# A change to a kernel

A Trainium2 kernel in Tile. Each change is traced through the code before it is run; then its result is given, and at the end why.

## The inputs

From the reference program:

~~~python
D_MODEL = 2048
BATCH = 1
SEQ = 128
DEPTH = 2
DEC_BATCH = 1
DEC_SEQ = 128
PAST_LEN = 128
GRID_W = 64
CHUNK = 128
QBLOCK = 128
A_WIDTH = 1024
A_GROUPS = 8
A_GDIM = A_WIDTH // A_GROUPS
NA_HEADS = 16
NA_HEAD_DIM = 64
NA_WIDTH = NA_HEADS * NA_HEAD_DIM
NA_KH_MAX = 8
NA_KW = 16
D_FF = 4 * D_MODEL
ROPE_THETA = 10000.0
EPS = 1e-6
N_MOD = 6
IN_COLS = 2 * A_WIDTH + 3 * NA_WIDTH + 2 * D_MODEL
SPLITS = [int(s) for s in np.cumsum([A_WIDTH, A_WIDTH, NA_WIDTH, NA_WIDTH, NA_WIDTH, D_MODEL])]
kernel_name = 'hybrid_gmlp_natten_prefix_diffusion_step'
_first_inputs = setup_inputs
_narrow_inputs = setup_inputs
~~~

The reference program's inputs, by name, type and shape:

~~~text
x_prompt: float32 [1, 128, 2048]
x_sample: float32 [1, 128, 2048]
cache_ctx_k: float32 [1, 2, 16, 128, 64]
cache_ctx_v: float32 [1, 2, 16, 128, 64]
c: float32 [1, 2048]
c_ctx: float32 [2048]
w_mod: float32 [2, 2048, 12288]
b_mod: float32 [2, 12288]
g_pre_mix: float32 [2, 2048]
g_post_mix: float32 [2, 2048]
g_pre_ffn: float32 [2, 2048]
g_post_ffn: float32 [2, 2048]
w_in: float32 [2, 2048, 9216]
sgu_ln_g: float32 [2, 1024]
sgu_ln_b: float32 [2, 1024]
sgu_w: float32 [2, 8, 128, 128]
sgu_b: float32 [2, 8, 128]
na_rpb: float32 [2, 16, 15, 31]
w_pa: float32 [2, 1024, 2048]
w_pb: float32 [2, 1024, 2048]
w_out: float32 [2, 2048, 2048]
w_ff1: float32 [2, 2048, 8192]
w_ff2: float32 [2, 8192, 2048]
~~~

## The kernel

This version passes the check below. Parts that the changes do not touch are left out, as marked.

~~~python
import numpy as np
import concourse.bass as bass
import concourse.tile as tile
from concourse import mybir
from concourse.masks import make_identity
F32 = mybir.dt.float32
BF16 = mybir.dt.bfloat16
F32R = mybir.dt.float32r
U8 = mybir.dt.uint8
AF = mybir.ActivationFunctionType
OP = mybir.AluOpType
AX = mybir.AxisListType
D = 2048
T = 256
DEPTH = 2
EPS = 1e-6
NEG = -3.0e38
RAW_BUFS = 6
MOD_BUFS = 4
SPLIT_BUFS = 4
HELD = 10
RAW_HELD = 3
BUFS = 42
S2_BUFS = 6
LEAD = 7
START_MODS = [2, 2, 2, 2, 4, 4, 0]
MOD_QUADS = []
for _l in range(DEPTH):
    for _ms in ((1, 0), (2,), (4, 3), (5,)):
        MOD_QUADS += [(_l, _m, _q) for _q in range(4) for _m in _ms]
BG_LIMIT = 5.0
MOD_LIMIT = [2.0, 2.0, 2.0, 2.0]
START_SPLIT = 3
FINE_MODS = [0, 4, 4, 0, 0, 0, 0]
ENDS = [20, 33, 44, 48]
PE_QUADS = set(range(11)) | {12, 14, 16, 18, 38, 42}
FIN_LAG = 4
MOD_AGE = 4
START_BUFS = 6
PACE = [0.6, 0.92, 0.92, 0.92]
S_START = 60
S_STEP = 4
MOD_ON_PE = [n in PE_QUADS for n in range(48)]
LAST = [11, 4, 11, 4]
CHAIN_AT = (0, 1, 3, 4, 6, 7, 9, 11, 12)
AHEAD = [0] * 9 + [1, 2, 3, 4, 5, 6] + [6] * 6 + [7, 8, 9]
SWAP16 = [i ^ 16 for i in range(32)]
class Job:
    __slots__ = ("src", "raw", "group", "kh", "parts", "mod", "fine", "after")
    def __init__(self, src, group=None, kh=0, mod=None, fine=False):
        self.src, self.group, self.kh, self.mod, self.fine = src, group, kh, mod, fine
        self.raw = self.parts = None
        self.after = 0
class Group:
    __slots__ = ("n", "tok", "rhs", "post", "ps", "part", "acc")
    def __init__(self, n, rhs, post, tok=False):
        self.n, self.rhs, self.post, self.tok = n, rhs, post, tok
        self.ps = self.acc = None
        self.part = False
def _metered(load, key, fn, fixed, per_k):
    def call(out, *a, **k):
        n = 1
        for d in out.shape[1:]:
            n *= d
        load[key] += fixed + per_k * n / 1000.0
        return fn(out, *a, **k)
    return call
class _Meter:
    def __init__(self, load, eng):
        self.load, self.eng = load, eng
    def __getattr__(self, name):
        fast = name in ("tensor_scalar", "tensor_copy")
        return _metered(self.load, "dve", getattr(self.eng, name), 0.08, 0.55 if fast else 1.05)
def body(tc, io):
    nc = tc.nc
    pools = [
        tc.tile_pool(name="const", bufs=1),
        tc.tile_pool(name="u4", bufs=BUFS),
        tc.tile_pool(name="s2", bufs=S2_BUFS),
        tc.tile_pool(name="tiny", bufs=16),
        tc.tile_pool(name="psm", bufs=2, space=bass.MemoryType.PSUM),
        tc.tile_pool(name="psa", bufs=4, space=bass.MemoryType.PSUM),
        tc.tile_pool(name="psd", bufs=1, space=bass.MemoryType.DRAM),
# ... lines 84 to 87 left out
    def u4(dt=F32, name="u4"):
        return u4p.tile([128, 1024], dt, tag="u4", name=name)
    def s2(dt=F32):
        return s2p.tile([128, 512], dt, tag="s2", name="s2")
    def tiny(n):
        return tinyp.tile([128, 16], F32, tag="tiny", name="tiny")[:, :n]
    def aux():
        return psa.tile([128, 512], F32, tag="aux", name="aux")
    def v4(t, n=4):
        return t.rearrange("p (b t) -> p b t", b=n)
    def f(t):
        return t.bitcast(F32)
    load = dict(dve=0.0, act=0.0)
    act = _metered(load, "act", nc.scalar.activation, 0.2, 0.83)
    dve = _Meter(load, nc.vector)
    tt = dve.tensor_tensor
    X = {}
    def load_x(src):
        for c in range(4):
            X[c] = v4(u4())
            nc.sync.dma_start(X[c], src[:, 4 * c:4 * c + 4, :])
    cT = cst.tile([128, 16, 2], F32, name="cT")
    nc.sync.dma_start(cT, io["cT"])
    bmod = cst.tile([128, DEPTH, 6, 16], F32, name="bmod")
    gv = cst.tile([128, DEPTH, 4, 16], F32, name="gv")
    nc.sync.dma_start(bmod, io["bmod"])
    nc.sync.dma_start(gv, io["gv"])
    ropec = cst.tile([128, 2, 128], F32, name="ropec")
    cmask = cst.tile([128, 128], U8, name="cmask")
    csw = cst.tile([128, 16, 32], F32, name="csw")
    dve.memset(csw, 0.0)
    act(csw[:, :, 0:2], cT, AF.Silu)
    sbc = cst.tile([128, 2, D], F32, name="sbc")
    c2 = sbc[:, 0, :32]
    nc.sync.dma_start(c2, io["c2"].rearrange("g (p f) -> (g p) f", f=32))
    act(c2, c2, AF.Silu)
    ident = cst.tile([128, 128], F32, name="ident")
    make_identity(nc, ident)
    ones = cst.tile([128, 128], F32, name="ones")
    dve.memset(ones, 1.0)
    epsb = cst.tile([128, 1], F32, name="epsb")
    dve.memset(epsb, EPS)
    neg = cst.tile([128, 1], F32, name="neg")
    dve.memset(neg, NEG)
    sd = psd.tile([2, D], F32, name="sd")
    mv = cst.tile([128, DEPTH, 6, 16, 2], F32, name="mv")
    junk = cst.tile([128, 1024], BF16, name="junk")
    dump = cst.tile([128, 512], BF16, name="dump")
    gd = psd.tile([DEPTH, 2, 2, D], F32, name="gd")
    ready = set()
    def mat(l, m, kt, g):
        assert (l, m, kt) in ready
        return mv[:, l, m, kt, g:g + 1]
    def derive(l, m, k0, nk):
        ready.update((l, m, k) for k in range(k0, k0 + nk))
        d = mv[:, l, m, k0:k0 + nk, :]
        if m in (1, 4):
            g = gv[:, l, 0 if m == 1 else 2, k0:k0 + nk]
            dve.scalar_tensor_tensor(d, d, 1.0, g[:, :, None].to_broadcast([128, nk, 2]), op0=OP.add, op1=OP.mult)
        elif m in (2, 5):
            g = gv[:, l, 1 if m == 2 else 3, k0:k0 + nk]
            tt(d, d, g[:, :, None].to_broadcast([128, nk, 2]), op=OP.mult)
    def mod_dot(job):
        l, m, q, k = job.mod
        if k == 0:
# ... lines 153 to 164 left out
    bg, bgm = [], []
    def pump(queue):
        if queue:
            try:
                next(queue[0])
            except StopIteration:
                queue.pop(0)
    def drain(queue):
        while queue:
            pump(queue)
    def mod_fin(l, m, k0, nb, accs_ps):
        accs = s2()[:, :128 * nb]
        act(accs, accs_ps[:, :128 * nb], AF.Copy)
        for _ in range(FIN_LAG):
# ... lines 179 to 187 left out
        tt(d, d, bm, op=OP.add)
        derive(l, m, k0, nb)
    def mod_mm(job):
        l, m, q, k = job.mod
        nk, k0, nb = (4, 4 * (k % 4), 2) if job.fine else (2, 2 * k, 4)
# ... lines 193 to 202 left out
    def mod_jobs(n):
        l, m, q = MOD_QUADS[n]
        return [Job(io["wm"][8 * n + k], mod=(l, m, q, k), fine=n < 2) for k in range(8)]
    def quad():
        return v4(u4(F32R)), v4(u4(F32R))
    def rms_cols(src):
        r = tiny(src.shape[1])
        act(r, src, AF.Sqrt, bias=epsb, scale=1.0 / D)
        dve.reciprocal(r, r)
        return r
    def spread(r):
        o = aux()
        for g in range(2):
            nc.tensor.transpose(o[:, 128 * g:128 * g + 128], r[:, g:g + 1].to_broadcast([128, 128]), ident)
        return o
    def fold(acc, sq, first):
        s = v4(sq)
        tt(s[:, 0:2, :], s[:, 0:2, :], s[:, 2:4, :], op=OP.add)
        if first:
            tt(acc, s[:, 0, :], s[:, 1, :], op=OP.add)
        else:
            tt(s[:, 0, :], s[:, 0, :], s[:, 1, :], op=OP.add)
            tt(acc, acc, s[:, 0, :], op=OP.add)
    def h_part(todo, tiles, r2, l, ma, mb, c, steps, flush):
        def finish():
            t, s = todo.pop(0)
            tt(low[:, s, :], t[:, s, :], f(high[:, s, :]), op=OP.subtract)
        t, (high, low) = tiles
        for b0, n in steps:
            s = slice(b0, b0 + n)
            if r2 is not None:
                tt(t[:, s, :], X[c][:, s, :], r2[:, None, :T].to_broadcast([128, n, T]), op=OP.mult)
            for b in range(b0, b0 + n):
                for g in range(2):
                    w = t[:, b, 128 * g:128 * g + 128]
                    sc, sh = mat(l, ma, 4 * c + b, g), mat(l, mb, 4 * c + b, g)
                    if g == 0 or n == 1:
                        dve.tensor_scalar(w, w, sc, sh, op0=OP.mult, op1=OP.add)
                    else:
                        act(w, w, AF.Identity, scale=sc, bias=sh)
            act(high[:, s, :], t[:, s, :], AF.Copy)
            todo.append((t, s))
            if len(todo) > 1:
                finish()
        while flush and todo:
            finish()
    def split(job):
        wh, wl = v4(u4(F32R, "wh"), 2), v4(u4(F32R, "wl"), 2)
        r = v4(job.raw, 2)
        act(wh, r, AF.Copy)
        tt(wl, r, f(wh), op=OP.subtract)
        job.parts = (wh, wl)
    def mm_half(job, gs=(0, 1)):
        G = job.group
        if G.ps is None:
            G.ps = psm.tile([128, 1024], F32, tag="mm", name="mm")
        wh, wl = job.parts
        n = (2 if job.kh < 2 else 4) if G.part else 2 * G.n
        for j in range(2):
            kt = 2 * job.kh + j
            hl = [h[:, kt % 4, :] for h in G.rhs[kt // 4]]
            first, last = kt % n == 0, kt % n == n - 1
            if G.tok:
                for g in gs:
                    o = G.ps[:, 512 * g:512 * g + 512]
                    hh, lo = (h[:, 128 * g:128 * g + 128] for h in hl)
                    nc.tensor.matmul(o, hh, wh[:, j, :], start=first, stop=False)
                    nc.tensor.matmul(o, hh, wl[:, j, :], start=False, stop=False)
                    nc.tensor.matmul(o, lo, wh[:, j, :], start=False, stop=last)
            else:
                hh, lo = hl
                for b in range(4):
                    o = G.ps[:, T * b:T * b + T]
                    s = slice(128 * b, 128 * b + 128)
                    kw = dict(skip_group_check=True)
                    nc.tensor.matmul(o, wh[:, j, s], hh, start=first and b % 2 == 0, stop=False, **kw)
                    nc.tensor.matmul(o, wh[:, j, s], lo, start=False, stop=False, **kw)
                    nc.tensor.matmul(o, wl[:, j, s], hh, start=False, stop=last, **kw)
    def gtiles(src, G):
        return [Job(src[k], G, k) for k in range(G.n)]
    def mixing(l, hs):
        S = {}
        st = S.setdefault
        pre, seq = [], []
        def open_layer():
            S["wsT"] = u4()
            nc.sync.dma_start(S["wsT"], io["wsT"][l])
            for n in ("lng", "lnb", "bs"):
                t = u4()
                nc.sync.dma_start(t, io[n][l:l + 1, :].to_broadcast([128, 1024]))
                S[n] = t
        def post_av(a):
            def post(ps, gs):
                if a == 0 and gs[0] == 0:
                    S["av"] = [u4(), u4()]
                for g in gs:
                    act(S["av"][g][:, 512 * a:512 * a + 512], ps[:, 512 * g:512 * g + 512], AF.Gelu_apprx_tanh)
            return post
        def post_au(a):
            def post(ps):
                t = u4()
                act(t, ps, AF.Gelu_apprx_tanh)
                st("u", []).append(t)
                if a == 0:
                    open_layer()
                else:
                    bg.append(sgu())
            return post
        def sgu():
# ... lines 312 to 322 left out
                dve.scalar_tensor_tensor(ag[:, 2:3], ag[:, 0:1], -1.0, ag[:, 3:4], op0=OP.mult, op1=OP.mult)
                yield
                act(a, a, AF.Identity, scale=ag[:, 3:4], bias=ag[:, 2:3])
                yield
                tt(a, a, S["lng"], op=OP.mult)
                yield
                tt(a, a, S["lnb"], op=OP.add)
                yield
            del S["lng"], S["lnb"]
            ws = v4(S["wsT"], 8)
            bs = v4(S["bs"], 8)
            ya = [quad() for _ in range(2)]
            for k in range(4):
                o = aux()
                for j in range(2):
                    for g in range(2):
                        gi = 2 * k + j
                        nc.tensor.matmul(o[:, T * j + 128 * g:T * j + 128 * g + 128],
                                         S["av"][g][:, 128 * gi:128 * gi + 128], ws[:, gi, :], start=True, stop=True)
                yield
                t = s2()
# ... lines 344 to 348 left out
                yield
                hi, lo = (h[:, 2 * (k % 2):2 * (k % 2) + 2, :] for h in ya[k // 2])
                act(hi, t, AF.Copy)
                yield
                tt(lo, t, f(hi), op=OP.subtract)
            for n in ("av", "u", "wsT", "bs"):
                del S[n]
            S["yav"] += ya
        S["yav"], S["ybv"], S["mg"] = [], [], 0
        def rope(ap):
            sh = v4(s2())
            dve.stream_shuffle(sh, ap, SWAP16)
            tt(ap, ap, ropec[:, 0:1, :].to_broadcast([128, 4, 128]), op=OP.mult)
            yield
            tt(sh, sh, ropec[:, 1:2, :].to_broadcast([128, 4, 128]), op=OP.mult)
            tt(ap, ap, sh, op=OP.add)
        def post_q(a):
            def post(ps):
                t = u4()
                act(t, ps, AF.Copy, scale=0.125)
                st("q", []).append(v4(t))
                bg.append(rope(v4(t)[:, :, 128:]))
            return post
        def post_k(a):
            def post(ps):
                p = v4(ps)
                if a == 0:
                    S["kp"] = u4()
                t = v4(u4())
                nc.sync.dma_start(t[:, :, 128:], io["ckT"][l][:, 4 * a:4 * a + 4, :])
                act(t[:, :, :128], p[:, :, 128:], AF.Copy)
                act(v4(S["kp"], 8)[:, 4 * a:4 * a + 4, :], p[:, :, :128], AF.Copy)
                st("kx", []).append(t)
                bg.append(rope(t[:, :, :128]))
                if a == 1:
                    nc.sync.dma_start(io["state_k"][l], S["kp"])
            return post
        def post_v(a):
            def post(ps, gs):
                if a == 0:
                    S["v"] = [u4(), u4()]
                    load_bias(0)
                    S["cv"] = u4()
                    nc.sync.dma_start(S["cv"], io["cv"][l])
                for g in range(2):
                    act(S["v"][g][:, 512 * a:512 * a + 512], ps[:, 512 * g:512 * g + 512], AF.Copy)
                if a == 1:
                    nc.sync.dma_start(io["state_v"][l], S["v"][0])
                    bg.append(attention())
            return post
        def load_bias(t):
            b = s2()
            nc.sync.dma_start(b, io["bias"][l, t])
            S["bias", t] = b
        def attention():
            yb = [quad() for _ in range(2)]
            for t in range(4):
# ... lines 406 to 417 left out
                P = u4()
                p4 = v4(P)
                for s, e in ((0, 0), (1, 1), (1, 0), (0, 1)):
# ... lines 421 to 423 left out
                    else:
                        act(p4[:, 2 * s:2 * s + 2, 128:], o[:, :, 128:], AF.Copy)
                if t < 3:
                    load_bias(t + 1)
                mx, sm = tiny(4), tiny(4)
                dve.tensor_reduce(mx, p4, axis=AX.X, op=OP.max, negate=True)
                yield
                for i in range(4):
                    act(p4[:, i, :], p4[:, i, :], AF.Exp, bias=mx[:, i:i + 1], scale=1.0, accum_out=sm[:, i:i + 1])
                yield
                dve.reciprocal(sm, sm)
                yield
                for i in range(4):
                    act(p4[:, i, :], p4[:, i, :], AF.Copy, scale=sm[:, i:i + 1])
                yield
                pw, pc = aux(), aux()
                for i in range(4):
                    nc.tensor.transpose(pw[:, 128 * i:128 * i + 128], p4[:, i, :128], ident)
                for i in range(4):
                    nc.tensor.transpose(pc[:, 128 * i:128 * i + 128], p4[:, i, 128:], ident)
                tw, tcx = s2(), s2()
                act(tw, pw, AF.Copy)
                act(tcx, pc, AF.Copy)
                yield
                yield
                o = aux()
                for b in range(2):
                    for e, (w, p) in enumerate(((S["v"][1], tw), (S["cv"], tcx))):
                        for s in range(2):
                            h, i = 2 * (2 * t + b) + s, 2 * s + b
                            nc.tensor.matmul(o[64 * s:64 * s + 64, 128 * b:128 * b + 128], w[:, 64 * h:64 * h + 64],
                                             p[:, 128 * i:128 * i + 128], start=e == 0, stop=e == 1)
                hi, lo = (h[:, 2 * (t % 2):2 * (t % 2) + 2, 128:] for h in yb[t // 2])
                act(hi, v4(o)[:, 0:2, :], AF.Copy)
                yield
                tt(lo, v4(o)[:, 0:2, :], f(hi), op=OP.subtract)
            for t in range(2):
                sc = [aux(), aux()]
                kp = v4(S["kp"], 8)
                for b in range(4):
# ... lines 464 to 468 left out
                P = u4()
# ... lines 470 to 508 left out
        def until(key):
            def go():
                while not S[key]:
                    pump(bg)
            return go
        def post_gate(key):
            def post(ps, gs):
                t = u4()
                act(t, ps, AF.Tanh, scale=0.5)
                S[key] = t
            return post
        def post_pa(j):
            def post(ps, gs):
                t = S.pop("sg")
                dve.scalar_tensor_tensor(t, t, 1.0, ps, op0=OP.add, op1=OP.mult)
                m[j] = t
            return post
        def post_pb(j):
            def post(ps, gs):
                t = S.pop("sg")
                dve.scalar_tensor_tensor(t, t, 1.0, ps, op0=OP.add, op1=OP.mult)
                bg.append(merge(t, m.pop(j)))
            return post
        def merge(t, ma):
            tt(t, t, ma, op=OP.add)
            yield
            yield
            for e in range(2):
                o = aux()
                for b in range(2):
                    for g in range(2):
                        c = 512 * g + 256 * e + 128 * b
                        nc.tensor.transpose(o[:, T * b + 128 * g:T * b + 128 * g + 128], t[:, c:c + 128], ident)
                if e == 0:
                    mg.append(quad())
                    out = mg[-1]
                hi, lo = (h[:, 2 * e:2 * e + 2, :] for h in out)
                act(hi, v4(o, 2), AF.Copy, scale=0.5)
                yield
                yield
                dve.scalar_tensor_tensor(lo, v4(o, 2), 0.5, f(hi), op0=OP.mult, op1=OP.subtract)
                S["mg"] += 1
        def merged(n):
            def go():
                while S["mg"] < n:
                    pump(bg)
            return go
        Y = new_out(l, 2)
        def post_out(o):
            def post(ps, gs):
                if o == 0:
                    load_rows(io["x"] if l == 0 else xd)
                out_stats(Y, ps, o, gs)
            return post
# ... lines 563 to 593 left out
    def new_out(l, m):
        return {"l": l, "m": m, "st": [tiny(4) for _ in range(2)]}
    def load_rows(src):
        for o in range(4):
            X[o] = v4(u4(), 2)
            nc.sync.dma_start(X[o], src[:, o])
    def load_gate(Y):
        def go():
            l, m = Y["l"], Y["m"]
            o = aux()
            nc.tensor.transpose(o[:32, :128], mv[:, l, m].rearrange("p k g -> p (k g)"), ident)
            t = s2()[:32, :128]
            act(t, o[:32, :128], AF.Copy)
            d = gd[l, m // 3]
            nc.sync.dma_start(d.rearrange("g (k p) -> k g p", p=128), t)
            Y["y"] = []
            for k in range(4):
                y = v4(u4(), 2)
                Y["y"].append(y)
                for g in range(2):
                    nc.sync.dma_start(y[:, g, :], d[g:g + 1, 512 * k:512 * k + 512].to_broadcast([128, 512]))
        return go
    def out_stats(Y, src, o, gs):
        src = v4(src, 2)
        for g in gs:
            act(dump, src[:, g, :], AF.Square, accum_out=Y["st"][g][:, o:o + 1])
        for g in gs[::-1]:
            y = Y["y"][o][:, g, :]
            tt(y, src[:, g, :], y, op=OP.mult)
    def ffn(l, hs):
        seq = []
        Y = new_out(l, 5)
        acc = []
        def post_ff1(hid):
            def post(ps):
                t = u4()
                act(t, ps, AF.Relu)
                act(t, t, AF.Square)
                hid.append(quad())
                hi, lo = hid[-1]
                act(hi, v4(t), AF.Copy)
                tt(lo, v4(t), f(hi), op=OP.subtract)
            return post
        def post_ff1_rows(hid):
            def turn(t, g):
                yield
                o = aux()
                for b in range(4):
                    nc.tensor.transpose(o[:, 128 * b:128 * b + 128], t[:, 128 * b:128 * b + 128], ident)
                hi, lo = (h[:, :, 128 * g:128 * g + 128] for h in hid[0])
                act(hi, v4(o), AF.Copy)
                yield
                tt(lo, v4(o), f(hi), op=OP.subtract)
            def post(ps, gs):
                for g in gs:
                    if g == 0:
                        hid.append(quad())
                    t = s2()
                    act(t, ps[:, 512 * g:512 * g + 512], AF.Relu)
                    act(t, t, AF.Square)
                    bg.append(turn(t, g))
            return post
        def post_ff2(c, o):
            def post(ps, gs):
                if c == 0:
                    acc.append(u4())
                    act(acc[o], ps, AF.Copy)
                elif c < 3:
                    tt(acc[o], acc[o], ps, op=OP.add)
                else:
                    for g in gs:
                        w = slice(512 * g, 512 * g + 512)
                        tt(acc[o][:, w], acc[o][:, w], ps[:, w], op=OP.add)
                    out_stats(Y, acc[o], o, gs)
            return post
        for c in range(4):
            hid = []
            for o in range(4):
                rows = c == o == 0
                seq.append(gtiles(io["f1"][l, 4 * c + o],
                                  Group(8, hs, (post_ff1_rows if rows else post_ff1)(hid), rows)))
            for o in range(4):
                seq.append(gtiles(io["f2"][l, o, 8 * c:8 * c + 8], Group(8, hid, post_ff2(c, o), True)))
        return seq, Y
    def chain(Y, hs, nxt, spill, g):
        def rms(st):
            s = tiny(1)
            dve.tensor_reduce(s, st, axis=AX.X, op=OP.add)
            return rms_cols(s)
        r = rms(Y["st"][g])
        yield
        st = tiny(4)
        for o in range(4):
            x = X[o][:, g, :]
            dve.scalar_tensor_tensor(x, Y["y"][o][:, g, :], r, x, op0=OP.mult, op1=OP.add)
            if nxt is None:
                nc.sync.dma_start(io["y"][:, o, g], x)
                continue
            act(dump, x, AF.Square, accum_out=st[:, o:o + 1])
            if spill is not None:
                nc.sync.dma_start(spill[:, o, g], x)
        if nxt is None:
            return
        yield
        r2 = rms(st)
        yield
        ln, ma, mb = nxt
        w = slice(128 * g, 128 * g + 128)
        xr = {}
        def scaled(o):
            if o < 4:
                xr[o] = s2()
                dve.tensor_scalar(xr[o], X[o][:, g, :], r2, None, op0=OP.mult)
        scaled(0)
        yield
        last = None
        for o in range(4):
            if g == 0:
                hs.append(quad())
            scaled(o + 1)
            ps = aux()
            x = xr.pop(o)
            for b in range(4):
                nc.tensor.transpose(ps[:, 128 * b:128 * b + 128], x[:, 128 * b:128 * b + 128], ident)
            if last is not None:
                tt(*last, op=OP.subtract)
            t, ps = v4(s2()), v4(ps)
            if o % 2 == 0:
                for m, src, op in ((ma, ps, OP.mult), (mb, t, OP.add)):
                    mat(ln, m, 4 * o, g), mat(ln, m, 4 * o + 3, g)
                    tt(t, src, mv[:, ln, m, 4 * o:4 * o + 4, g:g + 1].to_broadcast([128, 4, 128]), op=op)
            else:
                for b in range(4):
                    act(t[:, b, :], ps[:, b, :], AF.Identity, scale=mat(ln, ma, 4 * o + b, g),
                        bias=mat(ln, mb, 4 * o + b, g))
            hi, lo = (h[:, :, w] for h in hs[o])
            act(hi, t, AF.Copy)
            last = lo, t, f(hi)
            yield
        tt(*last, op=OP.subtract)
    modi = [0]
    items, loads, mloads, mods = [], [], [], []
    def take_quads(n):
        r = []
        for k in range(modi[0], modi[0] + n):
            r += [(j, MOD_ON_PE[k]) for j in mod_jobs(k)]
        modi[0] += n
        mods.extend(r)
        mloads.extend(j for j, _ in r)
        return r
    def lay(seq):
        for s in seq:
            if not isinstance(s, list):
                items.append(s)
                continue
            for j in s:
                items.append((j, (0, 1), True))
                loads.append(j)
    def lay_halves(jobs, nows=None):
        for g in range(2):
            for k, j in enumerate(jobs):
                if nows is not None:
                    items.append(nows(8 * g + k))
                items.append((j, (g,), g == 1))
        loads.extend(jobs)
    def to_end(n, halves, k):
        def go():
            P["end"] = 8 * n
            pace(halves, k)
        return go
    def pace(halves, k):
        P["t0"], P["m0"] = P["t"], P["md"]
        P["ml"] = MOD_LIMIT[k]
        P["rate"] = (P["end"] - P["md"]) / (halves * PACE[k])
    def need(n):
        def go():
            while P["md"] < 8 * n:
                advance()
                one_mod()
            drain(bgm)
        return go
    def held(on):
        def go():
            P["held"], P["cap"] = on, HELD if on else SPLIT_BUFS
        return go
    def ahead(p):
        P["cap"] = HELD - max(0, p if p < 8 else 8 if p < 16 else p - 8) + AHEAD[p]
    chains = [[], []]
    def step(g, n, *args):
        def go():
            if n == 0:
                chains[g].append(chain(*args, g))
            if n in CHAIN_AT and chains[g]:
                pump(chains[g])
        return go
    hs = [[] for _ in range(2 * DEPTH)]
    def start_rest():
        nc.sync.dma_start(ropec, io["rope"])
        start["m"] = u4()[:, :128]
        nc.sync.dma_start(start["m"], io["cmask"])
        nc.sync.dma_start(sd.rearrange("g (p f) -> (g p) f", f=32), c2)
    def start_mask():
        dve.tensor_copy(cmask, start["m"])
    start = {}
    def start_norm():
        acc = s2()[:, :T]
        for c in range(4):
            sq = u4()
            act(v4(sq), X[c], AF.Square)
            fold(acc, sq, c == 0)
        o = aux()
        for g in range(2):
            nc.tensor.matmul(o[:, 2 * g:2 * g + 2], acc[:, 128 * g:128 * g + 128], ones[:, 0:2], start=True, stop=True)
        act(acc, spread(rms_cols(o[:, 0:4:2]))[:, :T], AF.Copy)
        start["r2"] = acc
        scale_x(0)
    def scale_x(*cs):
        for c in cs:
            tt(X[c], X[c], start["r2"][:, None, :].to_broadcast([128, 4, T]), op=OP.mult)
    def start_h(c, steps=((0, 1), (1, 1), (2, 2))):
        def go():
            drain(bgm)
            if steps[0][0] == 0:
                start["t"] = X[c], quad()
                hs[0].append(start["t"][1])
            if P["cap"] == 0:
                P["cap"] = 1
                advance()
            h_part([], start["t"], None, 0, 1, 0, c, steps, True)
            P["cap"] = SPLIT_BUFS if c == 3 else START_SPLIT
        return go
    def load_s():
        P["free"] = True
        pace(8 * (18 + 4 + 4 - LEAD), 0)
    def spread_s(force=False):
        while P["s"] and (force or P["t"] >= P["s0"]):
            g, k = P["s"].pop(0)
            nc.sync.dma_start(sbc[:, g, k], sd[g:g + 1, k].to_broadcast([128, 1024]))
            P["s0"] += S_STEP
    seqs = [mixing(0, hs[0]), ffn(0, hs[1]), mixing(1, hs[2]), ffn(1, hs[3])]
    lead = seqs[0][0][:LEAD]
    for gt in lead:
        gt[0].group.part = True
    def more(i, n, nxt):
        items.append(n)
        mloads.extend(j for j, _ in nxt[:n])
        del nxt[:n]
    def lead_job(j):
        j.after = len(mloads)
        items.append((j, (0, 1), True))
        loads.append(j)
    first = take_quads(2)
    mods[:] = nxt = [first[8 * m + 4 * c + k] for c in range(2) for m in range(2) for k in range(4)]
    mloads[:] = [j for j, _ in nxt[:8]]
    nxt = nxt[8:]
    load_x(io["xT"])
    items += [4, start_norm, lambda: drain(bgm), 4, start_h(0, ((0, 1), (1, 1))), lambda: scale_x(1, 2, 3)]
    for i, gt in enumerate(lead):
        if i == LEAD - 1:
            items.append(start_h(0, ((2, 2),)))
        lead_job(gt[0])
        more(i, FINE_MODS[i], nxt)
    for q in range(4):
        for i, gt in enumerate(lead):
            if i == LEAD - 1 and q < 3:
                items.append(start_h(q + 1))
            for j in gt[2 * q:2 * q + 2] if q else gt[1:2]:
                lead_job(j)
            if i == 4 and q < 2:
                items.append(start_mask if q else start_rest)
            if q < 3:
                if i == 0:
                    nxt = take_quads(2)
                    del mloads[-16:]
                more(i, START_MODS[i], nxt)
    items.append(load_s)
    xd = psd.tile([128, 4, 2, 512], F32, name="xd")
    take_quads(len(MOD_QUADS) - 8)
    lay(seqs[0][0][LEAD:-LAST[0]])
    for i in range(1, 5):
        seq, Y = seqs[i - 1]
        items += [need((12, 24, 36, 48)[i - 1]), load_gate(Y)]
        lay(seq[-LAST[i - 1]:-1])
        items.insert(len(items) - 8, held(True))
        items.append(need(ENDS[i - 1]))
        args = (Y, hs[i], (i // 2, 1, 0) if i % 2 == 0 else (i // 2, 4, 3), xd if i == 2 else None) if i < 4 else (
            Y, None, None, None)
        def first(p, a=args):
            def go():
                if p >= 8:
                    step(0, p - 8, *a)()
                    ahead(p - 8)
            return go
        lay_halves(seq[-1], first)
        if i == 4:
            items += [step(1, p, *args) for p in range(2)]
            break
        def second(p, a=args):
            def go():
                step(0, p + 8, *a)()
                step(1, p, *a)()
                ahead(p + 8)
            return go
        lay_halves(seqs[i][0][0], second)
        items.append(held(False))
        items.append(to_end(ENDS[i], 8 * (24 if i == 2 else 30), i))
        lay(seqs[i][0][1:-LAST[i]])
    P = dict(held=False, nl=0, nm=0, ns=0, live=0, mlive=0, sp=0, cap=0, md=0, t=0, free=False, ml=0.0, t0=0, m0=0, rate=0.0, s0=S_START,
             s=[(g, slice(k, k + 1024)) for g in range(2) for k in (0, 1024)], end=8 * ENDS[0])
    def fetch(j, name):
        j.raw = u4(name=name)
        j.after = P["t"]
        nc.sync.dma_start(j.raw, j.src)
    def advance():
        while True:
            moved = False
            if P["nm"] < min(len(mloads), P["end"]) and P["mlive"] < MOD_BUFS + (START_BUFS if P["nm"] < 64 else 0):
                fetch(mloads[P["nm"]], "mraw")
                P["mlive"] += 1
                P["nm"] += 1
                moved = True
            if P["nl"] < len(loads) and P["live"] < (RAW_HELD if P["held"] else RAW_BUFS) and loads[P["nl"]].after <= P["nm"]:
                fetch(loads[P["nl"]], "raw")
                P["nl"] += 1
                P["live"] += 1
                moved = True
            if P["ns"] < P["nl"] and P["sp"] < P["cap"]:
                split(loads[P["ns"]])
                P["ns"] += 1
                P["sp"] += 1
                P["live"] -= 1
                moved = True
            if not moved:
                return
    def one_mod():
        j, on_pe = mods[P["md"]]
        if not on_pe:
            spread_s(True)
        (mod_mm if on_pe else mod_dot)(j)
        P["md"] += 1
        P["mlive"] -= 1
    def quota():
        return P["m0"] + P["rate"] * (P["t"] - P["t0"])
    def ease(n):
        for k in load:
            load[k] = max(0.0, load[k] - 2.62 * n)
    for it in items:
        if callable(it):
            if not P["free"]:
                advance()
            it()
        elif isinstance(it, int):
            for _ in range(it):
                advance()
                one_mod()
        else:
            advance()
            job, gs, last = it
            pump(bgm)
            if max(load.values()) < BG_LIMIT:
                pump(bg)
            mm_half(job, gs)
            P["sp"] -= last
            P["t"] += len(gs) / 2 if job.group.tok else 1
            spread_s()
            if P["free"] and P["md"] < min(P["nm"], P["end"], quota()) and P["t"] - mods[P["md"]][0].after >= MOD_AGE:
                if not mods[P["md"]][1]:
                    if load["dve"] < P["ml"]:
                        one_mod()
                elif P["md"] + 1 < P["nm"] and P["t"] - mods[P["md"] + 1][0].after >= MOD_AGE:
                    one_mod()
                    one_mod()
            ease(len(gs) / 2)
            G = job.group
            if G.part and job.kh in (0, 1, 3, 5, 7):
                if job.kh == 0:
                    G.acc = u4()
                    act(G.acc, G.ps, AF.Copy)
                else:
                    tt(G.acc, G.acc, G.ps, op=OP.add)
                G.ps = None
                if job.kh == 7:
                    G.post(*((G.acc, gs) if G.tok else (G.acc,)))
                    G.acc = None
            elif job.kh == G.n - 1:
                G.post(*((G.ps, gs) if G.tok else (G.ps,)))
                if last:
                    G.ps = None
    ms.__exit__(None, None, None)
    for p in reversed(pools):
        p.__exit__(None, None, None)
def _tiles(w):
    n, g = w.shape[-2] // 256, w.shape[-1] // 512
    w = w.reshape(w.shape[:-2] + (n, 2, 128, g, 512))
    w = np.moveaxis(w, -2, -5)
    w = np.swapaxes(w, -3, -2)
    return np.ascontiguousarray(w).reshape(w.shape[:-2] + (1024,))
def _layout(I):
    f32 = np.float32
    L = DEPTH
    A = {}
    xx = np.concatenate([I["x_prompt"][0], I["x_sample"][0]], axis=0)
    A["x"] = xx.reshape(2, 128, 4, 512).transpose(1, 2, 0, 3)
    A["xT"] = xx.T.reshape(16, 128, T).transpose(1, 0, 2)
    cc = np.stack([I["c_ctx"], I["c"][0]], axis=-1)
    A["cT"] = cc.reshape(16, 128, 2).transpose(1, 0, 2)
    A["bmod"] = I["b_mod"].reshape(L, 6, 16, 128).transpose(3, 0, 1, 2)
    A["gv"] = np.stack([I["g_pre_mix"], I["g_post_mix"], I["g_pre_ffn"], I["g_post_ffn"]], axis=1).reshape(
        L, 4, 16, 128).transpose(3, 0, 1, 2)
    A["wi"] = _tiles(I["w_in"])
# ... lines 1004 to 1006 left out
    A["f1"] = _tiles(I["w_ff1"])
    A["f2"] = _tiles(I["w_ff2"])
# ... lines 1009 to 1026 left out
    rows = np.arange(2)
# ... lines 1028 to 1033 left out
    A["cmask"] = np.tile(~ok, (2, 2)).astype(f32)
# ... lines 1035 to 1046 left out
def kernel(**inputs):
# ... lines 1048 to 1051 left out
    io = {}
    for n, a in arrays.items():
        io[n] = nc.dram_tensor(n, a.shape, mybir.dt.from_np(a.dtype), kind="ExternalInput").ap()
    for n, s in (("y", (128, 4, 2, 512)), ("state_k", (DEPTH, 128, 1024)), ("state_v", (DEPTH, 128, 1024))):
        io[n] = nc.dram_tensor(n, s, F32, kind="ExternalOutput").ap()
# ... lines 1057 to 1065 left out
~~~

## The check

Each version is built for the chip and then run in the instruction-level simulator with its race detector on. The run must end, and the outputs must be finite and agree with the reference within bounds. A version can fail by a data race, a semaphore race, a deadlock, NaN or inf, wrong values, a read of memory that it has not written, or a refusal by the build. The simulator fills memory that was never written with NaN and refuses most reads of bytes that still belong to an earlier tile. Tile gives a tile its slot at its first write; tiles of one tag take their slots in the order in which the code first writes them, while other ready work may be reordered; a deadlock over slots is found when the kernel is built.

## Change 1, to the kernel above

~~~diff
--- before.py
+++ after.py
@@ -18,8 +18,8 @@
 RAW_BUFS = 6
 MOD_BUFS = 4
 SPLIT_BUFS = 4
-HELD = 10
-RAW_HELD = 3
+HELD = 11
+RAW_HELD = 2
 BUFS = 42
 S2_BUFS = 6
 LEAD = 7
@@ -29,11 +29,11 @@
     for _ms in ((1, 0), (2,), (4, 3), (5,)):
         MOD_QUADS += [(_l, _m, _q) for _q in range(4) for _m in _ms]
 BG_LIMIT = 5.0
-MOD_LIMIT = [2.0, 2.0, 2.0, 2.0]
+MOD_LIMIT = [4.0, 2.0, 3.0, 2.0]
 START_SPLIT = 3
 FINE_MODS = [0, 4, 4, 0, 0, 0, 0]
-ENDS = [20, 33, 44, 48]
-PE_QUADS = set(range(11)) | {12, 14, 16, 18, 38, 42}
+ENDS = [20, 35, 44, 48]
+PE_QUADS = set(range(11)) | {14}
 FIN_LAG = 4
 MOD_AGE = 4
 START_BUFS = 6
@@ -41,9 +41,10 @@
 S_START = 60
 S_STEP = 4
 MOD_ON_PE = [n in PE_QUADS for n in range(48)]
-LAST = [11, 4, 11, 4]
-CHAIN_AT = (0, 1, 3, 4, 6, 7, 9, 11, 12)
-AHEAD = [0] * 9 + [1, 2, 3, 4, 5, 6] + [6] * 6 + [7, 8, 9]
+LAST = [11, 6, 11, 6]
+CHAIN_AT = (0, 1, 3, 3, 6, 7, 7.5, 9, 10.5, 11, 12.5), (0, 1.5, 3, 3, 6, 8, 8.5, 10, 10.5, 12, 12.5)
+AHEAD = [(0, 0)] * 5 + [(1, 0), (2, 1), (2, 2), (3, 2), (4, 2), (4, 3), (4, 3), (5, 4)] + [(5, 5)] * 3 + [
+    (6, 5), (6, 6), (7, 6), (7, 7), (8, 8), (9, 9), (9, 9), (9, 9)]
 SWAP16 = [i ^ 16 for i in range(32)]
 class Job:
     __slots__ = ("src", "raw", "group", "kh", "parts", "mod", "fine", "after")
@@ -106,12 +107,11 @@
         for c in range(4):
             X[c] = v4(u4())
             nc.sync.dma_start(X[c], src[:, 4 * c:4 * c + 4, :])
+    load_x(io["xT"])
     cT = cst.tile([128, 16, 2], F32, name="cT")
     nc.sync.dma_start(cT, io["cT"])
     bmod = cst.tile([128, DEPTH, 6, 16], F32, name="bmod")
     gv = cst.tile([128, DEPTH, 4, 16], F32, name="gv")
-    nc.sync.dma_start(bmod, io["bmod"])
-    nc.sync.dma_start(gv, io["gv"])
     ropec = cst.tile([128, 2, 128], F32, name="ropec")
     cmask = cst.tile([128, 128], U8, name="cmask")
     csw = cst.tile([128, 16, 32], F32, name="csw")
@@ -119,8 +119,6 @@
     act(csw[:, :, 0:2], cT, AF.Silu)
     sbc = cst.tile([128, 2, D], F32, name="sbc")
     c2 = sbc[:, 0, :32]
-    nc.sync.dma_start(c2, io["c2"].rearrange("g (p f) -> (g p) f", f=32))
-    act(c2, c2, AF.Silu)
     ident = cst.tile([128, 128], F32, name="ident")
     make_identity(nc, ident)
     ones = cst.tile([128, 128], F32, name="ones")
@@ -246,11 +244,14 @@
                 finish()
         while flush and todo:
             finish()
-    def split(job):
-        wh, wl = v4(u4(F32R, "wh"), 2), v4(u4(F32R, "wl"), 2)
-        r = v4(job.raw, 2)
-        act(wh, r, AF.Copy)
-        tt(wl, r, f(wh), op=OP.subtract)
+    def split_high(job):
+        wh = v4(u4(F32R, "wh"), 2)
+        act(wh, v4(job.raw, 2), AF.Copy)
+        job.parts = (wh,)
+    def split_low(job):
+        wh, = job.parts
+        wl = v4(u4(F32R, "wl"), 2)
+        tt(wl, v4(job.raw, 2), f(wh), op=OP.subtract)
         job.parts = (wh, wl)
     def mm_half(job, gs=(0, 1)):
         G = job.group
@@ -329,6 +330,8 @@
                 tt(a, a, S["lnb"], op=OP.add)
                 yield
             del S["lng"], S["lnb"]
+            yield
+            yield
             ws = v4(S["wsT"], 8)
             bs = v4(S["bs"], 8)
             ya = [quad() for _ in range(2)]
@@ -436,6 +439,7 @@
                 for i in range(4):
                     act(p4[:, i, :], p4[:, i, :], AF.Copy, scale=sm[:, i:i + 1])
                 yield
+                yield
                 pw, pc = aux(), aux()
                 for i in range(4):
                     nc.tensor.transpose(pw[:, 128 * i:128 * i + 128], p4[:, i, :128], ident)
@@ -531,6 +535,7 @@
             return post
         def merge(t, ma):
             tt(t, t, ma, op=OP.add)
+            yield
             yield
             yield
             for e in range(2):
@@ -623,27 +628,22 @@
     def ffn(l, hs):
         seq = []
         Y = new_out(l, 5)
-        acc = []
-        def post_ff1(hid):
-            def post(ps):
-                t = u4()
-                act(t, ps, AF.Relu)
-                act(t, t, AF.Square)
-                hid.append(quad())
-                hi, lo = hid[-1]
-                act(hi, v4(t), AF.Copy)
-                tt(lo, v4(t), f(hi), op=OP.subtract)
-            return post
-        def post_ff1_rows(hid):
+        acc, done = [], [0] * 4
+        def turned():
+            while min(done) < 2:
+                pump(bg)
+            done[:] = [0] * 4
+        def post_ff1(hid, o):
             def turn(t, g):
                 yield
-                o = aux()
+                ps = aux()
                 for b in range(4):
-                    nc.tensor.transpose(o[:, 128 * b:128 * b + 128], t[:, 128 * b:128 * b + 128], ident)
-                hi, lo = (h[:, :, 128 * g:128 * g + 128] for h in hid[0])
-                act(hi, v4(o), AF.Copy)
-                yield
-                tt(lo, v4(o), f(hi), op=OP.subtract)
+                    nc.tensor.transpose(ps[:, 128 * b:128 * b + 128], t[:, 128 * b:128 * b + 128], ident)
+                hi, lo = (h[:, :, 128 * g:128 * g + 128] for h in hid[o])
+                act(hi, v4(ps), AF.Copy)
+                yield
+                tt(lo, v4(ps), f(hi), op=OP.subtract)
+                done[o] += 1
             def post(ps, gs):
                 for g in gs:
                     if g == 0:
@@ -669,11 +669,10 @@
         for c in range(4):
             hid = []
             for o in range(4):
-                rows = c == o == 0
-                seq.append(gtiles(io["f1"][l, 4 * c + o],
-                                  Group(8, hs, (post_ff1_rows if rows else post_ff1)(hid), rows)))
+                seq.append(gtiles(io["f1"][l, 4 * c + o], Group(8, hs, post_ff1(hid, o), True)))
             for o in range(4):
-                seq.append(gtiles(io["f2"][l, o, 8 * c:8 * c + 8], Group(8, hid, post_ff2(c, o), True)))
+                jobs = gtiles(io["f2"][l, o, 8 * c:8 * c + 8], Group(8, hid, post_ff2(c, o), True))
+                seq += [jobs[:6], turned, jobs[6:]] if o == 0 else [jobs]
         return seq, Y
     def chain(Y, hs, nxt, spill, g):
         def rms(st):
@@ -706,19 +705,15 @@
                 dve.tensor_scalar(xr[o], X[o][:, g, :], r2, None, op0=OP.mult)
         scaled(0)
         yield
-        last = None
         for o in range(4):
             if g == 0:
                 hs.append(quad())
-            scaled(o + 1)
             ps = aux()
             x = xr.pop(o)
             for b in range(4):
                 nc.tensor.transpose(ps[:, 128 * b:128 * b + 128], x[:, 128 * b:128 * b + 128], ident)
-            if last is not None:
-                tt(*last, op=OP.subtract)
             t, ps = v4(s2()), v4(ps)
-            if o % 2 == 0:
+            if o == 0:
                 for m, src, op in ((ma, ps, OP.mult), (mb, t, OP.add)):
                     mat(ln, m, 4 * o, g), mat(ln, m, 4 * o + 3, g)
                     tt(t, src, mv[:, ln, m, 4 * o:4 * o + 4, g:g + 1].to_broadcast([128, 4, 128]), op=op)
@@ -728,9 +723,11 @@
                         bias=mat(ln, mb, 4 * o + b, g))
             hi, lo = (h[:, :, w] for h in hs[o])
             act(hi, t, AF.Copy)
-            last = lo, t, f(hi)
+            scaled(o + 1)
+            if o:
+                yield
+            tt(lo, t, f(hi), op=OP.subtract)
             yield
-        tt(*last, op=OP.subtract)
     modi = [0]
     items, loads, mloads, mods = [], [], [], []
     def take_quads(n):
@@ -774,20 +771,24 @@
         return go
     def held(on):
         def go():
-            P["held"], P["cap"] = on, HELD if on else SPLIT_BUFS
+            P["held"], P["cap"], P["low"] = on, HELD if on else SPLIT_BUFS, 99
         return go
     def ahead(p):
-        P["cap"] = HELD - max(0, p if p < 8 else 8 if p < 16 else p - 8) + AHEAD[p]
+        own = HELD - max(0, p if p < 8 else 8 if p < 16 else p - 8)
+        P["cap"], P["low"] = own + AHEAD[p][0], own + AHEAD[p][1]
+        advance()
     chains = [[], []]
     def step(g, n, *args):
         def go():
             if n == 0:
-                chains[g].append(chain(*args, g))
-            if n in CHAIN_AT and chains[g]:
+                chains[g][:] = [chain(*args, g)]
+            for _ in range(CHAIN_AT[g].count(n)):
                 pump(chains[g])
         return go
     hs = [[] for _ in range(2 * DEPTH)]
     def start_rest():
+        nc.sync.dma_start(c2, io["c2"].rearrange("g (p f) -> (g p) f", f=32))
+        act(c2, c2, AF.Silu)
         nc.sync.dma_start(ropec, io["rope"])
         start["m"] = u4()[:, :128]
         nc.sync.dma_start(start["m"], io["cmask"])
@@ -816,9 +817,6 @@
             if steps[0][0] == 0:
                 start["t"] = X[c], quad()
                 hs[0].append(start["t"][1])
-            if P["cap"] == 0:
-                P["cap"] = 1
-                advance()
             h_part([], start["t"], None, 0, 1, 0, c, steps, True)
             P["cap"] = SPLIT_BUFS if c == 3 else START_SPLIT
         return go
@@ -846,8 +844,13 @@
     mods[:] = nxt = [first[8 * m + 4 * c + k] for c in range(2) for m in range(2) for k in range(4)]
     mloads[:] = [j for j, _ in nxt[:8]]
     nxt = nxt[8:]
-    load_x(io["xT"])
-    items += [4, start_norm, lambda: drain(bgm), 4, start_h(0, ((0, 1), (1, 1))), lambda: scale_x(1, 2, 3)]
+    def first_split():
+        P["cap"] = 1
+        advance()
+    def small():
+        nc.sync.dma_start(bmod, io["bmod"])
+        nc.sync.dma_start(gv, io["gv"])
+    items += [small, 4, start_norm, lambda: drain(bgm), first_split, 4, start_h(0, ((0, 1), (1, 1))), lambda: scale_x(1, 2, 3)]
     for i, gt in enumerate(lead):
         if i == LEAD - 1:
             items.append(start_h(0, ((2, 2),)))
@@ -883,22 +886,25 @@
                 if p >= 8:
                     step(0, p - 8, *a)()
                     ahead(p - 8)
+                    step(0, p - 7.5, *a)()
             return go
         lay_halves(seq[-1], first)
         if i == 4:
-            items += [step(1, p, *args) for p in range(2)]
+            items += [step(1, p, *args) for p in (0, 1.5)]
             break
         def second(p, a=args):
             def go():
+                step(1, p, *a)()
                 step(0, p + 8, *a)()
-                step(1, p, *a)()
                 ahead(p + 8)
+                step(0, p + 8.5, *a)()
+                step(1, p + 0.5, *a)()
             return go
         lay_halves(seqs[i][0][0], second)
         items.append(held(False))
         items.append(to_end(ENDS[i], 8 * (24 if i == 2 else 30), i))
         lay(seqs[i][0][1:-LAST[i]])
-    P = dict(held=False, nl=0, nm=0, ns=0, live=0, mlive=0, sp=0, cap=0, md=0, t=0, free=False, ml=0.0, t0=0, m0=0, rate=0.0, s0=S_START,
+    P = dict(held=False, nh=0, done=0, low=99, nl=0, nm=0, ns=0, live=0, mlive=0, cap=0, md=0, t=0, free=False, ml=0.0, t0=0, m0=0, rate=0.0, s0=S_START,
              s=[(g, slice(k, k + 1024)) for g in range(2) for k in (0, 1024)], end=8 * ENDS[0])
     def fetch(j, name):
         j.raw = u4(name=name)
@@ -917,10 +923,13 @@
                 P["nl"] += 1
                 P["live"] += 1
                 moved = True
-            if P["ns"] < P["nl"] and P["sp"] < P["cap"]:
-                split(loads[P["ns"]])
+            if P["nh"] < P["nl"] and P["nh"] - P["done"] < P["cap"]:
+                split_high(loads[P["nh"]])
+                P["nh"] += 1
+                moved = True
+            if P["ns"] < P["nh"] and P["ns"] - P["done"] < P["low"]:
+                split_low(loads[P["ns"]])
                 P["ns"] += 1
-                P["sp"] += 1
                 P["live"] -= 1
                 moved = True
             if not moved:
@@ -936,7 +945,7 @@
         return P["m0"] + P["rate"] * (P["t"] - P["t0"])
     def ease(n):
         for k in load:
-            load[k] = max(0.0, load[k] - 2.62 * n)
+            load[k] = max(0.0, load[k] - 2.9 * n)
     for it in items:
         if callable(it):
             if not P["free"]:
@@ -953,7 +962,7 @@
             if max(load.values()) < BG_LIMIT:
                 pump(bg)
             mm_half(job, gs)
-            P["sp"] -= last
+            P["done"] += last
             P["t"] += len(gs) / 2 if job.group.tok else 1
             spread_s()
             if P["free"] and P["md"] < min(P["nm"], P["end"], quota()) and P["t"] - mods[P["md"]][0].after >= MOD_AGE:
@@ -977,8 +986,7 @@
                     G.acc = None
             elif job.kh == G.n - 1:
                 G.post(*((G.ps, gs) if G.tok else (G.ps,)))
-                if last:
-                    G.ps = None
+                G.ps = None
     ms.__exit__(None, None, None)
     for p in reversed(pools):
         p.__exit__(None, None, None)
~~~

### Trace

1. The diff, hunk by hunk.
- Constants: `HELD` 11, `RAW_HELD` 2, mod limits, `ENDS[1]` 35, fewer `PE_QUADS`, `LAST` 6 for the ffn, `CHAIN_AT` per half, `AHEAD` as pairs (tag u4).
- Prologue: the `load_x`, `bmod`, `gv` and `c2` loads move.
- `split` becomes `split_high`/`split_low` (wh, wl, raw).
- Extra yields go into sgu, attention and merge.
- ffn: every f1 group is in row form, with `turn` per half (s2, aux) and the barrier `turned`.
- `chain`: later `scaled`, yields between hi and lo (s2, aux, hs quads).
- `held`, `ahead`, `step`, `start_rest`, `first_split`, `small`, and the call order in `first`/`second`.
- `advance` counters `nh`, `ns`, `done`, `low`; `ease` 2.9.
- `G.ps = None` after every post (tag mm).

2. Constants. Quads 12..19 give modulations 4 and 3 of layer 0, and `need(20)` covers them. Layer 1's 1 and 0 are quads 24..31, and 35 covers them. The gates need 12, 24, 36 and 48; `P["end"]` is 160, 280, 352, 384 at those points, so each `need` can end. `mat` asserts `ready`, and `need` also drains `bgm`. Every PE quad that the paired calls reach starts at an even `md` (multiples of 8), so paired calls stay inside a quad.

3. `LAST`. An ffn list ends with `jobs[:6], turned, jobs[6:]`, o1, o2, o3: six entries, four groups. `seq[-2]` is still 8 jobs, so `items.insert(len(items) - 8, held(True))` lands before group o2. `lay` appends the callable `turned` as an item.

4. Prologue. Are `bmod` and `gv` loaded before use? `small` is item 0, and their readers are `mod_fin`, `mod_dot` and `derive`, traced later. `c2` is loaded, passed through Silu and copied to `sd` in `start_rest`, in the q=0 pass. `sd` is read only in `spread_s`, at t >= 60 or before the first DVE mod, which is quad 11; the start issues only quads 0..7. `sbc` row 0 is overwritten after the `sd` store in code order, and the dependency is tracked. mod_dot, mod_mm and mod_fin are partly left out and are not judged.

5. `first_split`. `loads[0].after` is 8. The first `advance` fetches up to 10 mods, so `nm` passes 8 and the raw is present. `cap` 1 gives one high and one low, since `low` is 99. `start_h` then sets 3.

6. Split counters. Can `wh, wl = job.parts` meet a one-element tuple? In the held region the needed count is the remaining jobs of the second pass, or k+1 in the first.
- Last group, first half: cap 11, low 99, need at most 8.
- `ahead(0..7)`: low 11, 10, 9, 8, 7, 6, 6, 6 against 8-k. Enough.
- `ahead(8..15)`: own 3, low 5, 5, 6, 6, 7, 8, 8, 8 against 1..8. Index 15 needs exactly 8 and has 8.
- `ahead(16..23)`: low 8, 8, 7, 7, 7, 7, 6, 5 against 8, 7, ..., 1. Index 16 is exact again.

`AHEAD` has 5+8+3+8 = 24 entries, so index 23 exists. Raw is counted until `split_low`, so `live` cannot drop early. With two raws both high-only, raising `low` frees them. No short tuple arises.

7. Slots of u4 (42). At `held(True)` in an ffn: hid 8, X 4, y 4, acc 2 = 18; pairs 22 and raw 2 make 42. Could leftover mod raws make it 43 and close a cycle? Pace ends at 0.92·240 = 221 jobs against 232 before `held`, though the DVE limit may delay mods. Any such raw is released by a mod job that needs no later u4 tile, and each surplus prefetch waits on matmuls of this group whose tiles are already placed. No cycle forms. At index 0 the sum is 17+24 = 41; at index 6, with one hs quad, it is at most 13+2+17+2 = 34. Steady ffn: hs 8, hid 8, X 4, acc 4, pairs 8, raw 6, mod 4 = 42; the former u4 temporary is gone.

8. Chain pumps. The generator yields 4 times before the loop, then 1+2+2+2 = 7: eleven. Both `CHAIN_AT` tuples have 11 entries, and the lo of o=3 runs in the eleventh. Chain 0 writes hs[0] at 6, hs[1] at 7 and 7.5, hs[2] at 9 and 10.5, hs[3] at 11 and 12.5. Readers in the second group's first half are at 8, 10, 12 and 14. Chain 1 writes at 6, 8/8.5, 10/10.5, 12/12.5; its readers are at 8, 10, 12, 14, and the nows item precedes the matmul. At 8, `step(1, 8)` and `step(1, 8.5)` both come before item 10. Chain 1's writes to hs[o] follow chain 0's append.

9. For i = 4 the chain returns on its second pump and is popped; later pumps see an empty list. Chain 1 gets 0 and 1.5, both in its tuple.

10. s2 (6 slots). A chain holds t and the next xr: 2, so two chains hold 4. A `turn` adds one, after chain 0 has ended. In the steady ffn two t tiles live per group and drain within five pumps.

11. `turned`. Two turns per o cost 6 pumps, and a group offers 8. Is hid[2] written before kh = 4 reads it? Twelve earlier items and its own pump can serve 6 pumps. In the ffn the DVE limit is 2; taking about 2.3 for a mod, load after `ease` stays below 5, so pumps are rarely skipped. hid[3] is read only by kh 6 and 7, after `turned` forces all counts to 2. The halves of c=0, o=0 give one count each. `done` is reset before the next c's posts, so the loop ends.

12. `G.ps = None` after each half. Does a post read the other, unwritten half of the new tile? The halved groups use `post_av`, `post_ff1`, `out_stats` and the c=3 branch of `post_ff2`, all indexed by `gs`. The full-width readers (`post_gate`, `act(acc[o], ps)`) run only with (0, 1). Each half is its own bank with its own `start=first`, which by the Trainium skill's PSUM page clears only that bank. psm 2×2 banks plus aux 4 is 8.

13. Operands. The new f1 form streams 512 fp32 columns into one bank. Transposes go F32 to F32 aux, evacuated by ScalarE and VectorE. Subtracting PSUM and SBUF has one PSUM input, within that page's limit.

14. Extra yields in sgu, attention and merge leave data order inside each generator unchanged. `until` and `merged` pump until the counts arrive. attention and sgu are partly left out, so the peak of u4 in mixing cannot be formed.

15. Forecast: no printed line gives a fault. The riskiest new access is the kh = 4 read of hid[2] without a barrier, closed by the 12 preceding items' `pump(bg)` against 6 needed. Next is the exact low count at index 15, closed by `own + AHEAD[p][1]` = 8. The remaining risk is slot pressure in mixing.

Verdict before the run: it passes the check (chance of passing: 77 in 100).

### Result

The version passed the check. It also gave the right result on a Trainium2 chip.

## Why change 1 passed

A near version produced NaN or inf:

~~~text
output 0 (1, 128, 2048): relative error 2.854e-06 (under 2e-2 is asked for); farthest at (0, 125, 928): 34.37953186035156 for 34.37895202636719
output 1 (1, 128, 2048): relative error nan (under 2e-2 is asked for); farthest at (0, 0, 0): nan for -13.636969566345215; 262144 of 262144 elements are not finite
output 2 (1, 2, 16, 128, 64): relative error 2.398e-06 (under 2e-2 is asked for); farthest at (0, 1, 7, 109, 41): 21.582664489746094 for 21.582834243774414
output 3 (1, 2, 16, 128, 64): relative error 2.409e-06 (under 2e-2 is asked for); farthest at (0, 0, 10, 12, 7): 26.407323837280273 for 26.407466888427734
~~~

From that version to this one (the hunks that bear on the fault; 6 others are left out):

~~~diff
--- before.py
+++ after.py
@@ -890,5 +891,5 @@
         lay_halves(seq[-1], first)
         if i == 4:
-            items += [step(1, p, *args) for p in range(2)]
+            items += [step(1, p, *args) for p in (0, 1.5)]
             break
         def second(p, a=args):
~~~

The easiest place to break is the tail for `i == 4`, where nothing later pumps `chains[1]`. With `nxt` None, the first pump of `chain` ends at the `yield` after `r = rms(Y["st"][g])`. Only the second pump reaches `nc.sync.dma_start(io["y"][:, o, g], x)`.

`step` pumps `CHAIN_AT[g].count(n)` times, and half 1 of the new table starts `(0, 1.5, 3, 3, ...`. The passing line `for p in (0, 1.5)` meets both entries. The near version kept `for p in range(2)`: `count(0)` is 1 and `count(1)` is 0, so half 1 is pumped once and none of its four stores is issued.

The message fits. All 262144 = 128 × 2048 elements of output 1 are NaN, while outputs 0, 2 and 3 agree. `xx` puts the sample rows second, so g = 1 is that output. The NaN is likely the simulator's fill of never-written output memory; the message names no instruction. The deciding rule comes from the code: a pump happens only for an index listed in that half's tuple.

The kernel before the change held the same `range(2)`, protected by its shared `CHAIN_AT = (0, 1, 3, ...)`. The 6 other hunks of the near diff are not printed and are marked as not bearing on the fault, so the near version is read here with the new `CHAIN_AT` table.

The trace in hindsight. The forecast was right. Step 9 decided the place where the near version broke: "Chain 1 gets 0 and 1.5, both in its tuple", together with "the chain returns on its second pump". Step 8's eleven yields, step 6's low counts and step 7's totals of 42 and 41 recount correctly.

Step 11's "about 2.3 for a mod" is an estimate over left-out `mod_dot`, so its claim that pumps are rarely skipped was a guess. Step 7's argument about surplus mod raws was inference. The result shows that neither point led to a fault in this build, though not how often pumps are skipped. It also shows that the u4 pressure in mixing, which steps 14 and 15 left open because attention and sgu are partly left out, caused no deadlock. Step 15 ranked the read of `hid[2]` as riskiest and did not name the tail.

To carry over. When a pump table is split per half or given fractional indices, list the indices each caller passes, the hand-written tail of the last layer included, and count that every generator is pumped as far as its final store.
